# A change to a kernel

A Trainium2 kernel in raw Bass. Each change is traced through the code before it is run; then its result is given, and at the end why.

## The inputs

From the reference program:

~~~python
D_MODEL = 1024
BATCH = 1
SEQ = 128
DEPTH = 2
DEC_BATCH = 1
DEC_SEQ = 2048
PAST_LEN = 256
GRID_W = 64
N_MIXERS = 2
N_ATTN_LAYERS = (DEPTH + 1) // 2
N_MLSTM_LAYERS = DEPTH // 2
HEAD_DIM = 64
N_HEADS = D_MODEL // HEAD_DIM
N_KV_HEADS = N_HEADS // 4
GROUP = N_HEADS // N_KV_HEADS
WINDOW = 128
QBLK = 128
KWIN = QBLK + 2 * WINDOW
ROPE_BASE = 10000.0
ATTN_Q_DIM = N_HEADS * HEAD_DIM
ATTN_KV_DIM = N_KV_HEADS * HEAD_DIM
ATTN_IN_DIM = 2 * ATTN_Q_DIM + 2 * ATTN_KV_DIM
M_HEADS = 8
M_HD = D_MODEL // M_HEADS
M_DIM = M_HEADS * M_HD
M_CHUNK = 64
M_IN_DIM = 5 * M_DIM + 4 * M_HEADS
EPS = 1e-6
kernel_name = 'hybrid_dit_swa_mlstm_step'
_drawn_inputs = setup_inputs
def setup_inputs(seed: int = 0) -> dict:
    key = jax.random.key(seed)
    ks = jax.random.split(key, 24)
    def nrm(k, shape, s):
        return s * jax.random.normal(k, shape, dtype=jnp.float32)
    D = D_MODEL
    i_bias = nrm(ks[19], (N_MLSTM_LAYERS, 2, M_HEADS), 0.1)
    f_bias = 3.0 + nrm(ks[20], (N_MLSTM_LAYERS, 2, M_HEADS), 0.5)
    b_gates = jnp.stack([i_bias[:, 0], f_bias[:, 0], i_bias[:, 1], f_bias[:, 1]], axis=1).reshape(N_MLSTM_LAYERS, 4 * M_HEADS)
    return {
        'x_prompt': nrm(ks[0], (BATCH, SEQ, D), 1.0),
        'x_sample': nrm(ks[1], (DEC_BATCH, DEC_SEQ, D), 1.0),
        'cache_k': nrm(ks[2], (DEC_BATCH, N_ATTN_LAYERS, PAST_LEN, N_KV_HEADS, HEAD_DIM), 1.0),
        'cache_v': nrm(ks[3], (DEC_BATCH, N_ATTN_LAYERS, PAST_LEN, N_KV_HEADS, HEAD_DIM), 1.0),
        'state_C': nrm(ks[4], (DEC_BATCH, N_MLSTM_LAYERS, 2, M_HEADS, M_HD, M_HD), 0.5),
        'state_n': nrm(ks[5], (DEC_BATCH, N_MLSTM_LAYERS, 2, M_HEADS, M_HD), 0.5),
        'state_m': nrm(ks[6], (DEC_BATCH, N_MLSTM_LAYERS, 2, M_HEADS), 0.5),
        'c': nrm(ks[7], (DEC_BATCH, D), 1.0),
        'c_ctx': nrm(ks[8], (D,), 1.0),
        'attn_norm_w': 1.0 + nrm(ks[9], (N_ATTN_LAYERS, D), 0.02),
        'attn_ada_w': nrm(ks[10], (N_ATTN_LAYERS, D, 3 * D), 0.5 * D ** -0.5),
        'attn_ada_b': nrm(ks[11], (N_ATTN_LAYERS, 3 * D), 0.02),
        'attn_w_in': nrm(ks[12], (N_ATTN_LAYERS, D, ATTN_IN_DIM), D ** -0.5),
        'attn_sink': nrm(ks[13], (N_ATTN_LAYERS, N_HEADS), 0.5),
        'attn_w_out': nrm(ks[14], (N_ATTN_LAYERS, ATTN_Q_DIM, D), ATTN_Q_DIM ** -0.5),
        'mlstm_norm_w': 1.0 + nrm(ks[15], (N_MLSTM_LAYERS, D), 0.02),
        'mlstm_ada_w': nrm(ks[16], (N_MLSTM_LAYERS, D, 3 * D), 0.5 * D ** -0.5),
        'mlstm_ada_b': nrm(ks[17], (N_MLSTM_LAYERS, 3 * D), 0.02),
        'mlstm_w_in': nrm(ks[18], (N_MLSTM_LAYERS, D, M_IN_DIM), D ** -0.5),
        'mlstm_b_gates': b_gates,
        'mlstm_w_out': nrm(ks[21], (N_MLSTM_LAYERS, M_DIM, D), M_DIM ** -0.5),
        'final_norm_w': 1.0 + nrm(ks[22], (D,), 0.02),
    }
def setup_inputs(seed=0):
    import zlib
    import numpy as np
    out = dict(_drawn_inputs(seed))
    spreads = {}
    factors = {'state_m': 11.548,
     'attn_norm_w': 2.898,
     'attn_sink': 64.0,
     'final_norm_w': 21.443,
     'cache_k': 8.0,
     'cache_v': 8.0,
     'state_C': 3.294,
     'state_n': 3.922}
    for name, (base, spread) in spreads.items():
        noise = np.random.default_rng([zlib.crc32(name.encode()), seed]).standard_normal(out[name].shape)
        drawn = base * np.exp(spread * noise) if base else spread * noise
        out[name] = __import__('jax').numpy.asarray(drawn.astype(out[name].dtype))
    for name, factor in factors.items():
        out[name] = (out[name] * factor).astype(out[name].dtype)
    return out
~~~

## The kernel

This version passes the check below. Parts that the changes do not touch are left out, as marked.

~~~python
import math
from contextlib import ExitStack
import concourse.bass as bass
from concourse import mybir
F32 = mybir.dt.float32
F32R = mybir.dt.float32r
BF16 = mybir.dt.bfloat16
ALU = mybir.AluOpType
ACT = mybir.ActivationFunctionType
AX = mybir.AxisListType
ds = bass.ds
P = 128
D = 1024
KT = D // P
SAMPLE = 2048
NS = SAMPLE // P
CTX = NS
NT = NS + 1
T = NT * P
PAST = 256
HD = 64
NKV = 4
NHEAD = 16
MH = 8
# ... lines 25 to 27 left out
GROUPS = [(0, 4), (4, 8), (8, 11), (11, 14), (14, 17)]
NG = len(GROUPS)
KLAT = PAST
KREQ = KLAT + SAMPLE
KCOLS = KREQ + P
# ... lines 33 to 52 left out
def at(n):
    return n + 1
class Shelf:
    def __init__(self, nc, base):
        self.nc, self.at = nc, base
# ... lines 58 to 63 left out
def first_stage(E, s_first_lo):
    nc = E.nc
    tiles_only, gate_take, columns, late = (Shelf(nc, E.attn_where + x) for x in (0, 18432, 22528, 32000))
    sem = lambda n: E.semaphore(n)
    s_ident, s_vecrows, s_wmask, s_cond, s_bias = (sem(x) for x in (
        "ident_loaded", "vec_rows_loaded", "window_mask_loaded", "cond_loaded", "bias_rows_loaded"))
    s_raw, s_whi = (sem(x) for x in ("first_w_loaded", "first_w_hi"))
# ... lines 71 to 97 stand in the diff
    grow, gbias = [t[0:2, :] for t in gate_rows], [t[32:34, :] for t in gate_rows]
# ... lines 99 to 107 stand in the diff
    cond_of = lambda n: 1 if n == CTX else 0
    is_gate = lambda n: n % 6 >= 4
# ... lines 110 to 122 stand in the diff
            sp.dma_start(gbias[layer][r:r + 1, :], b[:, 2 * D:3 * D]).then_inc(s_bias, 16)
    def sync(sp, load_sinks):
        for n in range(4):
            load_chunk(sp, n)
# ... lines 127 to 143 stand in the diff
        sp.wait_ge(s_grow, 4)
        sp.dma_start(E.gates_dram[1], grow[1]).then_inc(s_gst, 16)
# ... lines 146 to 167 stand in the diff
            if n == 2:
# ... lines 169 to 171 left out
    def scalar(act):
        with nc.allow_non_contiguous_dma(reason="short vectors"):
            act.dma_start(cnd[:, 0, :], E.a["c"].rearrange("a (p k) -> p (a k)", k=KT)).then_inc(s_cond, 16)
            act.dma_start(cnd[:, 1, :], E.a["c_ctx"].rearrange("(p k) -> p k", k=KT)).then_inc(s_cond, 16)
            act.dma_start(E.ident[:, :], E.a["ident"]).then_inc(s_ident, 16)
            act.dma_start(vecrows[0:8, :], E.a["attn_norm_w"].rearrange("a (k p) -> (a k) p", p=P)).then_inc(s_vecrows, 16)
            act.dma_start(vecrows[8:24, :], E.a["attn_ada_b"][:, 0:2 * D].rearrange("a (k p) -> (a k) p", p=P)).then_inc(s_vecrows, 16)
            act.dma_start(vecrows[24:32, :], E.a["mlstm_norm_w"].rearrange("a (k p) -> (a k) p", p=P)).then_inc(s_vecrows, 16)
# ... lines 180 to 188 stand in the diff
            act.wait_ge(s_x[n % NX], 16 * (n // NX + 1))
            act.activation(junk, xb[n % NX][:, :].rearrange("p (k t) -> p k t", k=KT), ACT.Square, accum_out=ss[:, n:n + 1]).then_inc(s_sq, 1)
            act.wait_ge(s_sq, n + 1)
            act.activation(std[:, n:n + 1], ss[:, n:n + 1], ACT.Sqrt, bias=E.eps[:, 0:1], scale=1.0 / D).then_inc(s_std, 1)
        for n in range(3):
# ... lines 194 to 200 stand in the diff
        for n in range(2):
            act.wait_ge(s_tp, n + 1)
            load(n + NX)
        act.wait_ge(s_mod, 1)
        for n in range(NT):
            act.wait_ge(s_tp, n + 1)
            if 2 <= n and n + NX < NT:
                load(n + NX)
            if n >= 2:
                act.wait_ge(s_lo, n - 1)
# ... lines 211 to 217 left out
    def vector(dve):
# ... lines 219 to 229 left out
        def reciprocal(n):
            dve.wait_ge(s_std, n + 1)
            dve.reciprocal(rs[:, n:n + 1], std[:, n:n + 1]).then_inc(s_rs, 1)
# ... lines 233 to 240 left out
        def gate_row(n):
            layer = n // 6
            dve.wait_ge(s_gsum, gate_no(n) + 1)
            dve.wait_ge(s_bias, 32 * (layer + 1))
            cols = slice((n % 6 - 4) * 512, (n % 6 - 3) * 512)
            dve.tensor_tensor(grow[layer][:, cols], row_bank(n)[0:2, :], gbias[layer][:, cols], ALU.add).then_inc(s_grow, 1)
# ... lines 247 to 259 left out
        def modulate(n):
            dve.wait_ge(s_tp, n + 1)
            if n >= 2:
                dve.wait_ge(s_lo, n - 1)
            c = cond_of(n)
            for k in range(4, KT):
                last = dve.tensor_scalar(htmp[n % 2][:, k, :], hbank[n % 2][1][:, (k - 4) * P:(k - 3) * P],
                                         E.hscale[:, 0, c, k:k + 1], E.hshift[:, 0, c, k:k + 1], ALU.mult, ALU.add)
            last.then_inc(s_hd, 1)
        def low_part(n):
            dve.wait_ge(s_hi, n + 1)
            dve.tensor_tensor(E.h_lo[:, :, n * P:(n + 1) * P], htmp[n % 2][:, :, :],
                              E.h_hi[:, :, n * P:(n + 1) * P], ALU.subtract).then_inc(s_lo, 1)
        dve.wait_ge(s_vec, 1)
# ... lines 274 to 291 stand in the diff
                low_part(n - 1)
            if n + AHEAD < NT:
                reciprocal(n + AHEAD)
# ... lines 295 to 304 stand in the diff
    def turn_of(pe, n):
        layer, c = n // 6, n % 6
        pe.wait_ge(s_row, n + 1)
        if is_gate(n):
            pe.matmul(row_bank(n)[0:2, :], sel[:, :], rows[n % 2][:, :], start=True, stop=True).then_inc(s_gsum, 1)
            return
        if layer == 1:
            pe.wait_ge(s_mod, 1)
        for b in range(4):
            at0 = ((c % 2) * 4 + b) * 2
            ins = pe.matmul(modps[c // 2][:, at0:at0 + 2], rows[n % 2][:, b * P:(b + 1) * P], sel[:, :],
# ... lines 316 to 322 stand in the diff
                pe.wait_ge(s_grow, gate_no(n - 1) + 1)
        elif n >= 2:
            pe.wait_ge(s_row, n - 1)
        for k in range(KT):
            q = k % 4
            ins = pe.matmul(row_bank(n)[32 * q:32 * q + 32, :], silu[:, k, :], ada[n][:, k, :],
                            start=(k < 4), stop=(k >= 4))
        ins.then_inc(s_prod, 1)
# ... lines 331 to 344 stand in the diff
        pe.transpose(vecps[:, 0:48], vecrows, E.ident[0:48, 0:48]).then_inc(s_vec, 1)
# ... lines 346 to 362 stand in the diff
        turn(2)
        chunk(3)
# ... lines 365 to 379 stand in the diff
    S.s_lo, S.s_ha, S.s_hd, S.s_mod, S.s_grow, S.s_gst = s_lo, s_ha, s_hd, s_mod, s_grow, s_gst
    return S
class Projection:
    def __init__(self, E, ctx, tag, blocks_per_iter, buffers=None):
        nc = E.nc
        self.E, self.B = E, blocks_per_iter
        sb = lambda n, s, d=F32: ctx.enter_context(nc.sbuf_tensor(f"{tag}_{n}", s, d))
        sem = lambda n: E.semaphore(f"{tag}_{n}")
# ... lines 388 to 390 left out
        self.s_hi = sem("w_hi_ready")
        self.s_lo = sem("w_lo_ready")
# ... lines 393 to 410 left out
    def act_hi(self, act, n, loads):
        act.wait_ge(self.s_raw, at(loads * 16))
        for half in range(2):
            if half == 0:
                act.wait_ge(self.s_used, at(n))
            else:
                act.wait_ge(self.s_unit, at(n * NG))
            k = slice(4 * half, 4 * half + 4)
            act.copy(self.hi[:, k, :], self.raw[:, k, :]).then_inc(self.s_hi, 1)
    def dve_lo(self, dve, n, halves=(0, 1)):
        for half in halves:
            dve.wait_ge(self.s_hi, at(n * 2 + half + 1))
            k = slice(4 * half, 4 * half + 4)
            dve.tensor_tensor(self.lo[:, k, :], self.raw[:, k, :], self.hi[:, k, :],
                              ALU.subtract).then_inc(self.s_lo, 1)
# ... lines 426 to 428 left out
        E = self.E
# ... lines 430 to 445 left out
def phase_attn(E):
    nc = E.nc
    SWAP = [(p + 16) % 32 for p in range(32)]
    with ExitStack() as ctx:
        sem = lambda n: E.semaphore(n)
# ... lines 451 to 453 left out
        kT = sb("kT", [P, KCOLS])
# ... lines 455 to 466 left out
        k_hi = sb("k_hi", [P, KREQ], F32R)
# ... lines 468 to 474 left out
        J = Projection(E, ctx, "attn", 5, E.first_w)
        s_cs = [sem(f"rotary_loaded{b}") for b in range(2)]
        s_wo = sem("w_out_loaded")
        s_khi, s_klo, s_qhi, s_qlo = (sem(x) for x in ("keys_hi", "keys_lo", "queries_hi", "queries_lo"))
# ... lines 479 to 483 left out
        (s_S, s_nk, s_nm, s_p, s_pT, s_pTA, s_pTB, s_pv, s_sarg, s_es, s_den, s_rd, s_rs, s_gr, s_og, s_ogst) = (
            sem(x) for x in ("scores", "head_sinks", "neg_max", "probs", "probs_turned", "probsT_first_ready",
                             "probsT_second_ready", "pv_done", "sink_minus_max", "sink_exp", "denominator", "recip_den", "recip_spread",
                             "gate_over_den", "o_gated", "o_stored"))
# ... lines 488 to 492 left out
        E.og_tile = lambda t, j: t[:, :, (NT - 1 - j) * P:(NT - j) * P]
# ... lines 494 to 497 left out
        E.w_order = (1, 2, 0, 3, 4, 5, 6, 7)
# ... lines 499 to 501 left out
        ROPES = 3 * NG
# ... lines 503 to 509 stand in the diff
            return P if b == CTX else 4 * P if b in (0, NS - 1) else 5 * P
        def value_tiles(b):
            if b == CTX:
# ... lines 513 to 523 left out
        def scores_of(w):
            pair = E.PS[:, 2 * (w % 2):2 * (w % 2) + 2, :].rearrange("p a n -> p (a n)")
# ... lines 526 to 531 left out
        def keys_part(i):
            if i == NG:
                return slice(0, PAST)
            t0, wl, wc = lat_ctx(i)
            return slice(KLAT + t0, KLAT + t0 + wl)
# ... lines 537 to 549 left out
        E.count_from_one = count_from_one
        S = first_stage(E, J.s_lo)
        with nc.Block() as block:
            @block.sync
            def _(sp):
                def load_sinks():
                    sp.dma_start(sink[:, :], E.a["attn_sink"].partition_broadcast(P)).then_inc(s_const, 16)
# ... lines 557 to 581 left out
                def store(kv, sub):
                    sp.wait_ge(s_scaled, at((kv * 2 + sub + 1) * QUADS))
                    sp.wait_ge(s_og, at(kv * (2 * NT) + (sub + 1) * NT))
                    done = E.s_kept if (kv, sub) == (NKV - 1, 1) else s_ogst
                    sp.dma_start(E.ogT_dram[kv * 2 + sub], gT[:, :]).then_inc(done, 16)
                load_weights(0, 1)
                S.load_chunk(sp, 9)
                S.sync_ropes(sp)
# ... lines 590 to 596 stand in the diff
                        load_weights(kv, 1)
# ... lines 598 to 604 stand in the diff
                        sp.dma_start(kT[:, 0:PAST], E.ckt_dram[:, kv * PAST:(kv + 1) * PAST]).then_inc(s_ckl, 16)
# ... lines 606 to 651 left out
            def _(pool):
# ... lines 653 to 710 left out
                for kv in range(NKV):
                    head(kv, kv == NKV - 1)
            @block.scalar
# ... lines 714 to 723 stand in the diff
                            act.wait_ge(s_release, at(kv * (5 * NG) + NG))
                        ins = act.copy(kT[HD:P, KLAT + t0:KLAT + t0 + wl], kT[0:HD, KLAT + t0:KLAT + t0 + wl])
                        if wc:
                            act.copy(kT[HD:P, KREQ:KREQ + P], kT[0:HD, KREQ:KREQ + P]).then_inc(s_kdup, 1)
                        else:
                            ins.then_inc(s_kdup, 1)
                        if kv == 0:
                            continue
# ... lines 732 to 742 stand in the diff
                        n_lat = min(z, NS) - a
                        src = E.bank[4 + r][:, 0:(z - a) * HD].rearrange("p (t d) -> p t d", d=HD)
                        if n_lat:
                            ins = act.copy(vS[:, VT_LAT + a:VT_LAT + a + n_lat, :], src[:, 0:n_lat, :])
                        if z > NS:
# ... lines 748 to 756 stand in the diff
                        J.act_hi(act, kv * 5 + 2 + 2 * sub, kv * 6 + 4 + 2 * sub)
# ... lines 758 to 810 left out
            def _(dve):
                copy_rows, gate_row, mods = S.vector(dve)
# ... lines 813 to 830 left out
                def head(kv, last):
# ... lines 832 to 835 left out
                    for m, kind in enumerate(kinds):
# ... lines 837 to 873 left out
                        def gate(b):
# ... lines 875 to 885 left out
                            dve.tensor_tensor(g, weighted, g, ALU.mult).then_inc(s_og, 1)
                        def keys_low(i):
                            c = keys_part(i)
                            dve.wait_ge(s_khi, at(kv * (NG + 1) + i + 1))
                            dve.tensor_tensor(k_lo[:, c], kT[:, c], k_hi[:, c], ALU.subtract).then_inc(s_klo, 1)
# ... lines 891 to 894 left out
                        for g in range(NG):
# ... lines 896 to 902 stand in the diff
                                    dve.wait_ge(s_S, at(kv * (2 * NU)))
                                rope_unit(kv, rope, m, HD, kT, KLAT, KREQ, g)
                                if g == 0:
                                    dve.wait_ge(s_ogst, at(kv * 32))
                                dve.tensor_copy(gT[HD:P, tok], unit_bank(kv, m, g)[HD:P, 0:w]).then_inc(s_release, 1)
                                rope += 1
# ... lines 909 to 919 stand in the diff
                                    dve.wait_ge(s_S, at(kv * (2 * NU) + NU))
                                ins = rope_unit(kv, rope, m, P, qT, 0, CTX * P, g)
                                if lat_ctx(g)[2]:
                                    ins.then_inc(s_release, 1)
                                else:
                                    dve.wait_ge(s_cos, at(kv * ROPES + rope + 1))
                                    dve.sem_inc(s_release, 1)
                                rope += 1
# ... lines 928 to 947 stand in the diff
                                    dve.wait_ge(s_vT, at(kv * 4 + 4))
                                    dve.wait_ge(s_nk, at(kv + 1))
                                    if kv == 0:
                                        dve.wait_ge(S.s_gst, 32)
# ... lines 952 to 990 left out
            def _(pe):
                def unit(kv, m, g, k0=0, k1=KT):
                    sub = m // 2 - 1
                    if k0 > 0 or (kv, m) == (0, 0):
                        pass
# ... lines 996 to 1005 stand in the diff
                        elif g == 0:
                            pe.wait_ge(s_pTA, at(kv * (2 * LONG) + LONG))
                            pe.wait_ge(s_pTB, at(kv * (2 * NT) + NT))
                        elif g == 2 and sub == 0:
                            pe.wait_ge(s_kvo, at(kv * 2 + 2))
                        elif g == 3:
                            pe.wait_ge(s_release, at(kv * NB + NG * m + 1))
                        elif g == 4 and sub == 1:
                            pe.wait_ge(s_og, at(kv * (2 * NT) + NT))
                    elif m != 1 and g < 4:
                        pe.wait_ge(s_nm, at(kv * (2 * NU) + (NU if m == 3 else 0) - (2 if g < 2 and (kv or m) else 0)))
                    else:
                        pe.wait_ge(s_release, at(kv * NB + NG * m + g - 3))
                    J.pe_slices(pe, kv * 5 + m, g, unit_bank(kv, m, g), k0, k1)
# ... lines 1020 to 1033 left out
                def attend(kv, sub, after):
# ... lines 1035 to 1037 left out
                    def scores(b):
# ... lines 1039 to 1047 left out
                        k0, k1 = KLAT + max(b - 1, 0) * P, KLAT + min(b + 2, NS) * P
# ... lines 1049 to 1059 left out
                    def turn(b):
                        pe.wait_ge(s_pTA, at((kv * 2 + sub) * LONG + long_before(b)))
                        pe.wait_ge(s_pTB, at(bbase + b))
                        n = len(value_tiles(b))
                        tiles = [(hh, t) for hh in range(2) for t in range(n)]
                        low, high = tiles, tiles[PAIRED:] + tiles[:PAIRED]
                        pe.wait_ge(s_p, at(base + 2 * b + 2))
                        for i, pair in enumerate(zip(low, high)):
                            if i == PAIRED:
                                pe.wait_ge(s_upper, at((kv * 2 + sub) * LONG + long_before(b + 1)))
                            for half, (hh, t) in enumerate(pair):
                                r = slice(half * HD, half * HD + HD)
                                ins = pe.transpose(turned_half(hh * n + t, half), prob[(2 * b + hh) % 4][r, t * P:(t + 1) * P],
                                                   E.ident[r, r])
                            if n == 5 and i == 1:
                                ins.then_inc(s_upper, 1)
                        ins.then_inc(s_pT, 2)
# ... lines 1077 to 1105 left out
                    for s in range(2, NT + 3):
# ... lines 1107 to 1122 left out
                        if s == 3:
                            pe.wait_ge(s_release, at(kv * NB + NG * m + 5))
# ... lines 1125 to 1128 left out
                        if s < NT + 1:
                            turn(s - 1)
                def first_tiles(k, og, w, start=False):
                    for n in range(2):
# ... lines 1133 to 1166 stand in the diff
                            unit(kv, 0, g)
                    for g in range(NG if kv else 0):
                        unit(kv, 1, g)
# ... lines 1170 to 1185 left out
def first_output(E, L, take):
    nc = E.nc
    sem = lambda n: E.semaphore(f"{n}_out0")
    w_lo = E.w_low
    w_hi = E.w_hi
    xb = [take(f"xb{j}_out0", [P, D]) for j in (1, 0)][::-1]
# ... lines 1192 to 1195 left out
    ss, std, rs, gbias = small[:, 0:2], small[:, 2:4], small[:, 4:6], small[0:4 * MH, 6:7]
# ... lines 1197 to 1207 left out
    s_sq, s_std, s_rs, s_xn, s_tp, s_ha, s_hd, s_hi, s_lo = (sem(x) for x in (
# ... lines 1209 to 1211 left out
    s_x = [sem(f"x_loaded{j}") for j in range(2)]
# ... lines 1213 to 1217 left out
    hbank = [E.bank[4:6], E.bank[6:8]]
# ... lines 1219 to 1237 left out
        with nc.allow_non_contiguous_dma(reason="bias column"):
# ... lines 1239 to 1427 left out
    O.s_y, O.s_nat, O.s_flat, O.s_chunks, O.s_consts, O.s_m0, O.s_causal, O.s_rows, O.s_st, O.s_ha, O.s_hd = (
        s_y, s_nat, s_flat, s_chunks, s_consts, s_m0, s_causal, s_rows, s_st, s_ha, s_hd)
# ... lines 1430 to 1434 left out
class GateTiles:
    def __init__(self, E, nat, shelf):
        self.E = E
        tile = lambda name, shape: shelf(f"gt_{name}", shape)
        sem = lambda n: E.semaphore(f"gt_{n}")
# ... lines 1440 to 1445 left out
        self.entry, self.last, self.nlast = (tile(n, [P, 8]) for n in ("entry", "last", "nlast"))
# ... lines 1447 to 1460 left out
    def act_abs(self, act, s_chunks):
        pair = lambda t: t[:, :].rearrange("p (d t) -> p d t", d=2)
# ... lines 1463 to 1495 left out
    def dve(self, dve, s_consts, s_m0, J):
        E = self.E
# ... lines 1498 to 1503 left out
        pair = lambda t: t[:, :].rearrange("p (d t) -> p d t", d=2)
# ... lines 1505 to 1507 left out
        for n, (rows, G, lf, b, U, R) in enumerate(sets):
# ... lines 1509 to 1512 left out
        for rows, G, lf, b, U, R in sets:
# ... lines 1514 to 1516 left out
        for rows, G, lf, b, U, R in sets:
            dve.tensor_tensor(pair(U), part(G, 0), pair(b), ALU.subtract).then_inc(self.s_U, 1)
        for n, (rows, G, lf, b, U, R) in enumerate(sets):
# ... lines 1520 to 1532 left out
        rows = E.bank[2][0:1, :].rearrange("p (x y c) -> p x y c", x=2, c=NS)
# ... lines 1534 to 1557 left out
        def columns(q, bank):
            for d in range(2):
                src = E.bank[bank][:, d * P:(d + 1) * P].rearrange("p (h c) -> p h c", c=NS)
                dve.tensor_copy(stored(q)[:, d], src).then_inc(self.s_done, 1)
# ... lines 1562 to 1572 left out
        E = self.E
# ... lines 1574 to 1580 left out
    def turn(self, pe, bank, t):
        for d in range(2):
            ins = pe.transpose(self.E.bank[bank][:, d * P:(d + 1) * P], t[:, d * P:(d + 1) * P], self.E.ident[:, :])
        return ins
    def pe_entry(self, pe):
        E = self.E
# ... lines 1587 to 1599 left out
        E = self.E
# ... lines 1601 to 1610 left out
class FinalOutput:
    def __init__(self, E):
        self.E = E
        sem = lambda n: E.semaphore(f"{n}_out1")
# ... lines 1615 to 1623 left out
        self.scaled = [slot(E.h_full, 6 + j) for j in range(2)]
        self.xb = [slot(E.h_hi_full, j) for j in range(3)]
# ... lines 1626 to 1628 left out
        self.ss, self.std, self.rs = (E.h_hi_full[:, 0, 2048 + 2 * j:2050 + 2 * j] for j in range(3))
# ... lines 1630 to 1636 left out
        self.s_x = [sem(f"x_loaded{j}") for j in range(3)]
# ... lines 1638 to 1641 left out
        with self.E.nc.allow_non_contiguous_dma(reason="512-byte rows"):
# ... lines 1643 to 1648 left out
        E = self.E
# ... lines 1650 to 1692 left out
        E = self.E
# ... lines 1694 to 1711 left out
        E = self.E
# ... lines 1713 to 1745 left out
        E = self.E
# ... lines 1747 to 1776 left out
def phase_mlstm(E):
# ... lines 1778 to 1780 left out
    with ExitStack() as ctx:
        fixed = Shelf(nc, E.where)
        sb = lambda n, s, d=F32: fixed(f"m_{n}", s, d)
        sem = lambda n: E.semaphore(f"m_{n}")
        E.causal = sb("causal", [P, 2, P])
        E.cols = sb("gate_columns", [P, MH, NT, 3, 2])
        E.decay = sb("decay_factors", [P, 2, MH, NS])
        weights = sb("w_raw", [P, KT, P]), sb("w_hi", [P, KT, P], F32R), sb("w_lo", [P, KT, P], F32R)
        nat = Shelf(nc, fixed.at)
        kT = sb("kT", [P, T])
# ... lines 1791 to 1805 left out
        J = Projection(E, ctx, "mlstm", 5, weights)
# ... lines 1807 to 1833 left out
        E.count_from_one = count_from_one
# ... lines 1835 to 1839 left out
        with nc.Block() as block:
# ... lines 1841 to 2062 left out
            def _(dve):
# ... lines 2064 to 2069 left out
                def head(h, last):
# ... lines 2071 to 2105 left out
                    for s in range(STEPS):
                        if s < NT:
# ... lines 2108 to 2110 left out
                            S = E.bank[s % 2][:, 0:P].unsqueeze(1).to_broadcast([P, 2, P])
# ... lines 2112 to 2145 left out
            def _(pe):
# ... lines 2147 to 2165 left out
                def head(h, last):
                    def unit(u):
                        if u == 0:
                            pe.wait_ge(s_P, at(h * NT))
                        elif u == 2:
                            pe.wait_ge(s_hm, at(h * NT))
                        elif u == 3 and h == 0:
                            pe.wait_ge(L.s_done, 5)
                        elif 4 <= u < 4 + NA:
                            pe.wait_ge(s_relA, at(h * NA + u - 3))
                        elif u >= 4:
                            pe.wait_ge(s_relD, at(h * NG + u - 3 - NA))
                        J.pe_unit(pe, h * 5 + 1 + u // NG, u % NG, E.bank[u % 4])
# ... lines 2179 to 2270 left out
def build(nc, a, outs):
    E = Env()
    E.nc, E.a = nc, a
    (E.out_prompt, E.out_sample, new_k, new_v, E.new_C, E.new_n, E.new_m) = outs
    E.out_prompt = E.out_prompt[0]
    E.out_sample = E.out_sample[0]
    E.new_k = new_k[0, 0].rearrange("s h d -> s (h d)")
    E.new_v = new_v[0, 0].rearrange("s h d -> s (h d)")
    E.cache_v = a["cache_v"][0, 0].rearrange("(t p) h d -> p t (h d)", p=P)
    E.x_tile = lambda n: a["x_sample"][0, ds(n * P, P), :] if not isinstance(n, int) else a["x_sample"][0, n * P:(n + 1) * P, :]
    dram = lambda n, s: nc.dram_tensor(n, s, F32, kind="Internal").ap()
    E.gates_dram = dram("gate_rows", [2, 2, D])
    E.ckt_dram = dram("cached_keys_turned", [P, NKV * PAST])
    E.recip_dram = dram("reciprocals_by_token", [2 * NKV, 3, 2, 4 * P])
    E.ogT_dram = dram("gated_output", [KT, P, T])
    E.x1_dram = dram("layer0_output", [T, D])
    E.gate_dram = dram("gates_by_token", [4 * MH, SAMPLE])
    E.gate_ctx_dram = dram("gates_by_token_ctx", [4 * MH, P])
    E.rows_lat = dram("gate_rows_mlstm", [MH * NS, 4, P])
    E.rows_ctx = dram("gate_rows_mlstm_ctx", [MH, 4, P])
    with ExitStack() as ctx:
        sb = lambda n, s, d=F32: ctx.enter_context(nc.sbuf_tensor(n, s, d))
        E.s_tick = ctx.enter_context(nc.semaphore("tick"))
        E.s_kept = ctx.enter_context(nc.semaphore("last_attention_output_stored"))
# ... lines 2295 to 2298 left out
        E.semaphore = semaphore
        E.from_one = lambda: list(phase_semaphores)
# ... lines 2301 to 2304 left out
        E.start_at_one = start_at_one
# ... lines 2306 to 2311 left out
        E.PS = ctx.enter_context(nc.psum_tensor("psum", [P, 8, 512], F32))
        E.bank = [E.PS[:, b, :] for b in range(8)]
        E.ident = sb("ident", [P, P])
        E.eps = sb("eps", [P, 1])
        E.one = sb("one", [P, 1])
        E.hscale = sb("hscale", [P, 2, 2, KT])
        E.hshift = sb("hshift", [P, 2, 2, KT])
# ... lines 2319 to 2375 left out
~~~

## The check

Each version is built for the chip and then run in the instruction-level simulator with its race detector on. The run must end, and the outputs must be finite and agree with the reference within bounds. A version can fail by a data race, a semaphore race, a deadlock, NaN or inf, wrong values, a read of memory that it has not written, or a refusal by the build. The simulator fills memory that was never written with NaN and refuses most reads of bytes that still belong to an earlier tile.

## Change 1, to the kernel above

~~~diff
--- before.py
+++ after.py
@@ -71,27 +71,26 @@
     s_exp, s_silu, s_sel, s_vec, s_vecs = (sem(x) for x in (
         "cond_exp", "cond_silu", "row_sum_selector", "vec_turned", "vec_copied"))
     s_ck, s_ckt, s_ckc, s_cko = (sem(x) for x in ("ck_loaded", "ck_turned", "ck_copied", "ck_stored"))
-    s_ada = [sem(f"ada_loaded{j}") for j in range(4)]
+    s_ada = [sem(f"ada_loaded{j}") for j in range(6)]
     s_prod, s_row, s_gsum, s_grow, s_gst, s_turned, s_mod = (sem(x) for x in (
         "adaln_products", "adaln_rows", "gate_rows_summed", "gate_rows_ready", "gate_rows_stored",
         "adaln_turned", "mod_vectors"))
     NX = 4
     s_x = [sem(f"x_loaded{j}") for j in range(NX)]
-    s_sq, s_std, s_rs, s_diag, s_tp, s_ha, s_hd, s_hi, s_lo = (sem(x) for x in (
-        "sum_of_squares", "root_mean_square", "rms_reciprocal", "diagonal_ready", "transposed",
+    s_sq, s_std, s_rs, s_xn, s_tp, s_ha, s_hd, s_hi, s_lo = (sem(x) for x in (
+        "sum_of_squares", "root_mean_square", "rms_reciprocal", "tokens_scaled", "transposed",
         "modulated_act", "modulated_dve", "hi_part", "lo_part"))
     xb = [tiles_only(f"xb{j}", [P, D]) for j in range(4)]
     ss, std, rs = (tiles_only(x, [P, NT]) for x in ("ss", "std", "rs"))
     cnd, cnd_e = (tiles_only(x, [P, 2, KT]) for x in ("cnd", "cnd_e"))
-    diag = [tiles_only(f"diag{j}", [P, P]) for j in range(2)]
     htmp = [columns(f"htmp{j}", [P, KT, P]) for j in range(2)]
     pair = [E.arena[:, 3:7, :].rearrange("p a (b m) -> p (a b) m", m=512), late("ada1", [P, KT, 512])[:, :, :]]
-    unborn = [E.h_full[:, :, x * P:(x + 4) * P] for x in (8, 12)]
-    ada = pair + unborn + [pair[j] for j in (0, 1, 0, 1, 0, 1, 1, 1)]
-    used_by = (None, None, None, None, 0, 1, 4, 5, 6, 7, 9, 10)
-    silu = late("silu", [P, KT, 32])
-    vecs = late("vecs", [P, 48])
-    sel = late("sel", [P, 2])
+    unborn = [t[:, :, x * P:(x + 4) * P] for t in (E.h_full, E.h_hi_full) for x in (8, 12)]
+    ada = pair + unborn + [pair[j] for j in (0, 1, 0, 1, 1, 1)]
+    used_by = (None, None, None, None, None, None, 0, 1, 6, 7, 9, 10)
+    silu = columns("silu", [P, KT, 32])
+    vecs = columns("vecs", [P, 48])
+    sel = columns("sel", [P, 2])
     rows = [E.arena[:, 7, j * 512:(j + 1) * 512] for j in range(2)]
     gate_rows = [gate_take("gate_rows_biased", [34, D])[:, :],
                  E.arena[0:34, :, :].rearrange("p a n -> p (a n)")[:, 5 * D + 512:6 * D + 512]]
@@ -99,9 +98,9 @@
     raw, w_hi, w_lo = E.first_w
     vecrows = rows[1][0:48, 0:P]
     junk = E.h_full[:, :, CTX * P:T]
-    ckr = xb[3][:, :].rearrange("p (a h r d) -> p a h r d", a=2, h=NKV, r=2)
-    ckt = E.h_hi_full[:, KT - 1, D:2 * D]
-    modps, vecps = [E.bank[0][:, j * 2 * KT:(j + 1) * 2 * KT] for j in range(2)], E.bank[6]
+    ckr = late("ckr", [P, D])[:, :].rearrange("p (a h r d) -> p a h r d", a=2, h=NKV, r=2)
+    ckt = E.h_hi_full[:, :, CTX * P:T].rearrange("p (h x) t -> p h x t", x=2)
+    modps, vecps = [E.bank[0][:, 480 + j * 2 * KT:480 + (j + 1) * 2 * KT] for j in range(2)], E.bank[6]
     row_bank = lambda n: E.bank[2 + n % 2] if n < 4 else E.bank[2]
     hbank = [E.bank[4:6], E.bank[6:8]]
     x_src = lambda n: E.a["x_prompt"][0] if n == CTX else E.x_tile(n)
@@ -110,13 +109,13 @@
     gate_no = lambda n: 2 * (n // 6) + n % 6 - 4
     turn_no = lambda n: 4 * (n // 6) + n % 6
     AHEAD = 3
-    CHUNK_BEHIND = {5: 4, 8: 5, 11: 6, 14: 7}
+    CHUNK_BEHIND = {5: 4, 7: 5, 10: 6, 13: 7}
     def load_chunk(sp, n):
         layer, c = n // 6, n % 6
         w = E.a["attn_ada_w"] if layer == 0 else E.a["mlstm_ada_w"]
         if used_by[n] is not None:
             sp.wait_ge(s_prod, used_by[n] + 1)
-        sp.dma_start(ada[n], w[0].rearrange("(p k) m -> p k m", k=KT)[:, :, c * 512:(c + 1) * 512]).then_inc(s_ada[n % 4], 16)
+        sp.dma_start(ada[n], w[0].rearrange("(p k) m -> p k m", k=KT)[:, :, c * 512:(c + 1) * 512]).then_inc(s_ada[n % 6], 16)
     def load_bias(sp, layer):
         b = E.a["attn_ada_b"] if layer == 0 else E.a["mlstm_ada_b"]
         for r in range(2):
@@ -127,17 +126,21 @@
         for c0, src in attn_kv_columns(E, 0):
             sp.dma_start(raw[:, :, c0:c0 + HD], src).then_inc(s_raw, 16)
         load_bias(sp, 0)
-        load_sinks()
         load_chunk(sp, 4)
+        for r in range(2):
+            for k in range(2):
+                sp.dma_start(ckr[:, k, :, r, :], E.a["cache_k"][0, 0, k * P:(k + 1) * P]).then_inc(s_ck, 16)
         load_chunk(sp, 5)
-        sp.wait_ge(s_ckc, 1)
-        sp.dma_start(E.ckt_dram, ckt).then_inc(s_cko, 16)
         load_chunk(sp, 6)
         load_chunk(sp, 7)
+        sp.wait_ge(s_ckc, 1)
+        with nc.allow_non_contiguous_dma(reason="512-byte rows"):
+            sp.dma_start(E.ckt_dram.rearrange("p (k t) -> p k t", k=KT), E.h_hi_full[:, :, CTX * P:T]).then_inc(s_cko, 16)
+        load_sinks()
         sp.dma_start(E.wmask[:, :], E.a["window_mask"]).then_inc(s_wmask, 16)
-        load_chunk(sp, 8)
         sp.wait_ge(s_grow, 2)
         sp.dma_start(E.gates_dram[0], grow[0]).then_inc(s_gst, 16)
+        load_chunk(sp, 8)
     def sync_ropes(sp):
         sp.wait_ge(s_prod, 9)
     def sync_last(sp):
@@ -146,22 +149,20 @@
         sp.wait_ge(s_gst, 32)
         sp.wait_ge(s_wmask, 16)
     def gpsimd(pool):
-        def diagonal(n):
+        def scaled(n):
             pool.wait_ge(s_rs, n + 1)
-            if n >= 2:
-                pool.wait_ge(s_tp, n - 1)
             settle(E, pool)
-            pool.tensor_scalar(diag[n % 2][:, :], E.ident[:, :], rs[:, n:n + 1], None, ALU.mult).then_inc(s_diag, 1)
-        pool.wait_ge(s_ident, 16)
-        diagonal(0)
-        diagonal(1)
+            x = xb[n % NX][:, :]
+            pool.tensor_scalar(x, x, rs[:, n:n + 1], None, ALU.mult).then_inc(s_xn, 1)
+        scaled(0)
+        scaled(1)
         E.count_from_one(pool)
         for n in range(NT):
             if n + 2 < NT:
-                diagonal(n + 2)
+                scaled(n + 2)
             pool.wait_ge(s_ha, n + 1)
             pool.wait_ge(s_hd, n + 1)
-            if n == 8:
+            if n == CTX:
                 pool.wait_ge(s_cko, 16)
             settle(E, pool)
             pool.tensor_copy(E.h_hi[:, :, n * P:(n + 1) * P], htmp[n % 2][:, :, :]).then_inc(s_hi, 1)
@@ -180,9 +181,6 @@
             act.dma_start(vecrows[32:48, :], E.a["mlstm_ada_b"][:, 0:2 * D].rearrange("a (k p) -> (a k) p", p=P)).then_inc(s_vecrows, 16)
         act.wait_ge(s_cond, 32)
         act.activation(cnd_e[:, :, :], cnd[:, :, :], ACT.Exp, scale=-1.0).then_inc(s_exp, 1)
-        for r in range(2):
-            for k in range(2):
-                act.dma_start(ckr[:, k, :, r, :], E.a["cache_k"][0, 0, k * P:(k + 1) * P]).then_inc(s_ck, 16)
         def load(n):
             act.dma_start(xb[n % NX][:, :], x_src(n)).then_inc(s_x[n % NX], 16)
         def stats(n):
@@ -194,7 +192,6 @@
             load(n)
         act.wait_ge(s_silu, 2)
         stats(0)
-        act.wait_ge(s_ckt, 2)
         load(3)
         stats(1)
         stats(2)
@@ -274,18 +271,19 @@
         dve.tensor_copy(vecs[:, :], vecps[:, 0:48]).then_inc(s_vecs, 1)
         copy_rows(0)
         copy_rows(1)
-        for h in range(2):
-            dve.wait_ge(s_ckt, h + 1)
-            v = ckt.rearrange("p (h t) -> p h t", h=NKV)[:, :, h * P:(h + 1) * P]
-            ins = dve.tensor_copy(v, E.bank[4 + h][:, :].rearrange("p (h t) -> p h t", h=NKV))
-        ins.then_inc(s_ckc, 1)
-        for n in range(AHEAD):
-            reciprocal(n)
+        reciprocal(0)
+        reciprocal(1)
         copy_rows(2)
+        reciprocal(2)
         copy_rows(3)
         dve.wait_ge(s_vecs, 1)
         mods(0)
         dve.wait_ge(s_mod, 1)
+        def cached_keys():
+            for x in range(2):
+                dve.wait_ge(s_ckt, x + 1)
+                ins = dve.tensor_copy(ckt[:, :, x, :], E.bank[1 + 2 * x][:, :].rearrange("p (h t) -> p h t", h=NKV))
+            ins.then_inc(s_ckc, 1)
         for n in range(NT):
             modulate(n)
             if n >= 1:
@@ -295,10 +293,13 @@
             if n == 3:
                 dve.wait_ge(s_whi, 1)
                 dve.tensor_tensor(w_lo[:, :, :], raw[:, :, :], w_hi[:, :, :], ALU.subtract).then_inc(s_first_lo, 2)
+            if n == 6:
+                gate_row(4)
+                cached_keys()
+            if n == 8:
+                gate_row(5)
             if n + 1 in CHUNK_BEHIND:
                 copy_rows(CHUNK_BEHIND[n + 1])
-            if n in (6, 9):
-                gate_row(CHUNK_BEHIND[n - 1])
         low_part(NT - 1)
         copy_rows(8)
         return copy_rows, gate_row, mods
@@ -316,7 +317,7 @@
                             start=True, stop=True)
         ins.then_inc(s_turned, 1)
     def chunk_of(pe, n):
-        pe.wait_ge(s_ada[n % 4], 16 * (n // 4 + 1))
+        pe.wait_ge(s_ada[n % 6], 16 * (n // 6 + 1))
         if n >= 5:
             pe.wait_ge(s_row, n)
             if is_gate(n - 1):
@@ -331,14 +332,13 @@
     def tensor(pe, first_keys):
         chunk, turn = (lambda n: chunk_of(pe, n)), (lambda n: turn_of(pe, n))
         def transposes(n):
-            pe.wait_ge(s_diag, n + 1)
-            pe.wait_ge(s_x[n % NX], 16 * (n // NX + 1))
+            pe.wait_ge(s_xn, n + 1)
             if n >= 2:
                 pe.wait_ge(s_ha, n - 1)
                 pe.wait_ge(s_hd, n - 1)
             for k in range(KT):
-                last = pe.matmul(hbank[n % 2][k // 4][:, (k % 4) * P:(k % 4 + 1) * P],
-                                 xb[n % NX][:, k * P:(k + 1) * P], diag[n % 2][:, :], start=True, stop=True)
+                last = pe.transpose(hbank[n % 2][k // 4][:, (k % 4) * P:(k % 4 + 1) * P],
+                                    xb[n % NX][:, k * P:(k + 1) * P], E.ident[:, :])
             last.then_inc(s_tp, 1)
         pe.wait_ge(s_ident, 16)
         pe.wait_ge(s_vecrows, 64)
@@ -346,17 +346,10 @@
         pe.wait_ge(s_silu, 5)
         chunk(0)
         chunk(1)
-        pe.wait_ge(s_ck, 64)
-        for t in range(2):
-            for h in range(NKV):
-                ins = pe.transpose(E.bank[4 + t][:, h * P:(h + 1) * P],
-                                   ckr[:, t, h, :, :].rearrange("p r d -> p (r d)"), E.ident[:, :])
-            ins.then_inc(s_ckt, 1)
         pe.wait_ge(s_sel, 1)
         turn(0)
         chunk(2)
         turn(1)
-        pe.wait_ge(s_ckc, 1)
         pe.wait_ge(s_vecs, 1)
         transposes(0)
         transposes(1)
@@ -365,15 +358,23 @@
         turn(3)
         for t in range(2, NT):
             transposes(t)
+            if t - 1 in CHUNK_BEHIND:
+                turn(CHUNK_BEHIND[t - 1])
+            if t == 6:
+                pe.wait_ge(s_ck, 64)
+                pe.wait_ge(s_row, 4)
+                for x in range(2):
+                    for h in range(NKV):
+                        ins = pe.transpose(E.bank[1 + 2 * x][:, h * P:(h + 1) * P],
+                                           ckr[:, x, h, :, :].rearrange("p r d -> p (r d)"), E.ident[:, :])
+                    ins.then_inc(s_ckt, 1)
+            if t == 8:
+                pe.wait_ge(s_ckc, 1)
+            if t >= 8:
+                g, third = divmod(t - 8, 3)
+                first_keys(g, 3 * third, min(3 * third + 3, KT))
             if t in CHUNK_BEHIND:
                 chunk(CHUNK_BEHIND[t])
-            if t - 1 in CHUNK_BEHIND:
-                turn(CHUNK_BEHIND[t - 1])
-            if t == 7:
-                first_keys(0)
-            if t == 12:
-                pe.wait_ge(s_row, 4)
-                first_keys(1)
     S = Env()
     S.sync, S.sync_ropes, S.sync_last, S.load_chunk, S.load_bias = sync, sync_ropes, sync_last, load_chunk, load_bias
     S.gpsimd, S.scalar, S.vector, S.tensor, S.chunk_of, S.turn_of = gpsimd, scalar, vector, tensor, chunk_of, turn_of
@@ -503,7 +504,7 @@
         NB = 5 * NG
         def unit_bank(kv, m, g):
             if kv == 0 and m < 2:
-                return E.bank[((1, 3, 6, 7, 4), (1, 3, 0, 2, 1))[m][g]]
+                return E.bank[((1, 3, 0, 6, 7), (1, 3, 0, 7, 1))[m][g]]
             return E.bank[(4, 5, 7, 4, 6)[g] if kinds[m] == "g" else (0, 2, 1, 3)[(g + (NG if m == 1 else 0)) % 4]]
         kv_columns = lambda kv: attn_kv_columns(E, kv)
         def width(b):
@@ -590,7 +591,6 @@
                 rotary(0, 0, 0)
                 rotary(0, 0, 1)
                 S.load_bias(sp, 1)
-                S.load_chunk(sp, 10)
                 for kv in range(NKV):
                     last = kv == NKV - 1
                     if kv:
@@ -598,7 +598,6 @@
                     for g in range(2, NG):
                         rotary(kv, 0, g)
                     if kv == 0:
-                        S.load_chunk(sp, 11)
                         sp.wait_ge(S.s_gst, 16)
                     sp.wait_ge(s_S, at(kv * (2 * NU)))
                     with nc.allow_non_contiguous_dma(reason="rows of one head"):
@@ -714,10 +713,14 @@
             def _(act):
                 S.scalar(act)
                 act.wait_ge(s_ready, 1)
+                J.act_hi(act, 1, 3)
+                S.load_chunk(act, 10)
                 for kv in range(NKV):
                     for g in range(NG):
-                        if g == 3:
+                        if g == 3 and kv:
                             J.act_hi(act, kv * 5 + 1, kv * 6 + 3)
+                        if g == 3 and kv == 0:
+                            S.load_chunk(act, 11)
                         t0, wl, wc = lat_ctx(g)
                         act.wait_ge(s_rope, at(kv * ROPES + g + 1))
                         if wc:
@@ -732,11 +735,7 @@
                         act.wait_ge(s_kdup, at(kv * NG + g + 1))
                         act.copy(k_hi[:, keys_part(g)], kT[:, keys_part(g)]).then_inc(s_khi, 1)
                     if kv == 0:
-                        act.wait_ge(S.s_grow, 4)
                         act.wait_ge(S.s_gst, 16)
-                        act.wait_ge(s_kdup, at(NG))
-                        for g in range(NG):
-                            act.copy(k_hi[:, keys_part(g)], kT[:, keys_part(g)]).then_inc(s_khi, 1)
                     act.wait_ge(s_pv, at(kv * (2 * NT)))
                     for r, (a, z) in enumerate(VGROUPS):
                         act.wait_ge(s_vT, at(kv * 4 + r + 1))
@@ -748,9 +747,15 @@
                             ins = act.copy(vS[:, VT_REQ:VT_REQ + 1, :], src[:, CTX - a:CTX - a + 1, :])
                         ins.then_inc(s_vS, 1)
                     act.wait_ge(s_kvst, at(kv * 32))
+                    if kv == 0:
+                        act.wait_ge(S.s_grow, 4)
                     act.wait_ge(s_vT, at(kv * 4 + 4))
                     act.copy(kvout[:, 0, :], E.bank[7][:, 0:HD]).then_inc(s_kvo, 1)
                     act.copy(kvout[:, 1, :], E.bank[6][:, 0:HD]).then_inc(s_kvo, 1)
+                    if kv == 0:
+                        act.wait_ge(s_kdup, at(NG))
+                        for g in range(NG):
+                            act.copy(k_hi[:, keys_part(g)], kT[:, keys_part(g)]).then_inc(s_khi, 1)
                     act.wait_ge(s_ckl, at(kv * 16 + 16))
                     act.copy(k_hi[:, keys_part(NG)], kT[:, keys_part(NG)]).then_inc(s_khi, 1)
                     for sub in range(2):
@@ -896,7 +901,7 @@
                             t0, t1 = GROUPS[g]
                             w = (t1 - t0) * P
                             tok = slice(t0 * P, t1 * P)
-                            if g == NG - 1 and kind != "g":
+                            if g == NG - 1 and kind != "g" and (kv or m):
                                 J.dve_lo(dve, kv * 5 + m + 1)
                             if kind == "kv":
                                 if g == 0:
@@ -909,11 +914,12 @@
                                 if g == NG - 1 and kv:
                                     keys_low(0)
                                     keys_low(1)
-                                if kv == 0 and g == 2:
+                                if kv == 0 and g < 2:
+                                    J.dve_lo(dve, 1, (g,))
+                                if kv == 0 and g == 1:
                                     copy_rows(9)
-                                if kv == 0 and g == 3:
+                                if kv == 0 and g == 4:
                                     mods(1)
-                                if kv == 0 and g == 4:
                                     copy_rows(10)
                             elif kind == "q":
                                 if g == 0 and m == 3:
@@ -928,20 +934,15 @@
                                 if m == 1 and g < 3 and kv:
                                     keys_low(2 + g)
                                 if m == 1 and kv == 0:
-                                    if g in (0, 2):
+                                    if g in (1, 3):
                                         gate_row(10 + g // 2)
-                                    if g == 1:
+                                    if g == 2:
                                         copy_rows(11)
-                                    if g == 3:
-                                        keys_low(0)
-                                        keys_low(1)
-                                    if g == 4:
-                                        for i in range(2, NG):
-                                            keys_low(i)
                             else:
                                 if g == 0:
                                     if m == 2:
-                                        keys_low(NG)
+                                        for i in range(0 if kv == 0 else NG, NG + 1):
+                                            keys_low(i)
                                     for i in range(QPARTS):
                                         queries_low(i)
                                 if g == 0 and m == 2:
@@ -996,10 +997,7 @@
                     elif (kv, m) == (0, 1):
                         if g == 2:
                             pe.wait_ge(S.s_mod, 2)
-                        elif g == 3:
-                            pe.wait_ge(S.s_grow, 4)
-                        else:
-                            pe.wait_ge(s_release, at(NG + 1 if g == 4 else g + 1))
+                        pe.wait_ge(s_release, at((1, 2, 3, NG, NG + 1)[g]))
                     elif kinds[m] == "g":
                         if g == 0 and sub == 0:
                             pe.wait_ge(s_vS, at(kv * 3 + 3))
@@ -1133,34 +1131,33 @@
                         for half in range(2):
                             pe.matmul(E.bank[2 * n + half][:, :], og[n][:, k, :], w[:, k, half * 512:half * 512 + 512],
                                       start=start, stop=False)
-                def first_keys(g):
-                    if g == 0:
+                def first_keys(g, k0=0, k1=KT):
+                    if k0 == 0:
                         pe.wait_ge(s_ready, 1)
-                    pe.wait_ge(S.s_lo, GROUPS[g][1])
-                    unit(0, 0, g)
+                        pe.wait_ge(S.s_lo, GROUPS[g][1])
+                    unit(0, 0, g, k0, k1)
                 S.tensor(pe, first_keys)
                 S.chunk_of(pe, 8)
                 pe.wait_ge(S.s_ha, NS)
                 pe.wait_ge(S.s_hd, NS)
-                first_keys(2)
+                first_keys(3)
                 S.turn_of(pe, 8)
                 S.chunk_of(pe, 9)
-                first_keys(3)
+                first_keys(4)
+                unit(0, 1, 0)
                 S.turn_of(pe, 9)
-                pe.wait_ge(S.s_ha, NT)
-                pe.wait_ge(S.s_hd, NT)
-                first_keys(4)
                 S.chunk_of(pe, 10)
-                unit(0, 1, 0)
+                unit(0, 1, 1)
                 S.turn_of(pe, 10)
-                unit(0, 1, 1)
+                unit(0, 1, 2)
                 S.chunk_of(pe, 11)
-                unit(0, 1, 2)
-                S.turn_of(pe, 11)
                 values_turned(0)
                 unit(0, 1, 3)
+                S.turn_of(pe, 11)
+                unit(0, 1, 4)
+                pe.wait_ge(s_release, at(NG + 4))
                 keys_turned(0)
-                unit(0, 1, 4)
+                pe.wait_ge(S.s_grow, 4)
                 for kv in range(NKV):
                     if kv:
                         for g in range(1, NG):
~~~

### Trace

1. Hunks in order.
 - Setup: `s_ada` grows to six; `s_diag` becomes `s_xn`. `diag` is dropped, and `ada`/`used_by` are redrawn over `h_full` and `h_hi_full`. `silu`, `vecs`, `sel` move to `columns`, and `ckr` to `late`. `ckt` becomes the CTX tile of `h_hi_full`; `modps` moves to bank 0 columns 480:512.
 - `CHUNK_BEHIND` is retimed and `load_chunk` uses `n % 6`.
 - SP: `ckr` loads and the `ckt` store are reordered; chunk 8 goes after the gate store.
 - Pool scales `xb` in place and waits `s_cko` at CTX.
 - ACT loses the `ckr` loads and the `s_ckt` wait.
 - DVE: `cached_keys` at n=6; gate rows at 6 and 8.
 - PE: real transposes, cached keys into banks 1 and 3, `first_keys` in thirds.
 - Attention: `unit_bank` for kv 0 becomes (1,3,0,6,7)/(1,3,0,7,1). Chunks 10 and 11 load from ACT, `act_hi(1)` comes early, and `k_hi`/`keys_low` for kv 0 come later. DVE chunk work, PE waits and final PE order change.

2. Space: `columns` begins at 22528. Two `htmp` take 8192 (30720), `silu` 1024 (31744), `vecs` 192 (31936), `sel` 8 (31944). `late` begins at 32000, so there is room. `late` holds 16384 + 4096, ending at 52480. The attention tiles over these ranges are in omitted lines.

3. Are the ada buffers free in time? `used_by` for 6..11 is 0,1,6,7,9,10, the previous user of pair[0,1,0,1,1,1] each time. Semaphore values: chunk 4 waits `s_ada[4]` ≥ 16, chunk 10 waits 32; chunks 6..9 wait 32 on indices 0..3. Chunks 4 and 5 lie in `h_hi_full` tiles 8..15. Pool writes tile 8 after `s_ha` 9, hence after transposes(8); chunk(4) is issued at t=5 and chunk(5) at t=7. TensorE matmuls complete in program order, so both are done.

4. In-place scaling: does Pool overwrite `xb` under ACT's Square? `s_rs` n+1 follows `s_std`, which follows `s_sq`, which follows `s_x`. PE waits `s_xn`; the reload waits `s_tp`. Pool, SBUF to SBUF, is legal. The transpose computes x·rs turned, the same quantity as the diagonal product.

5. Cached keys: `ckr` has four loads of 16 and PE waits 64. Bank 3 held row 3, closed by `pe.wait_ge(s_row, 4)`; bank 1 is unused before. DVE copies to `ckt[:, :, x, :]`, tile index h*2+x. The DRAM column is (h*2+x)*128+t = h*256+x*128+t, the layout read at `kv * PAST`. The CTX tile is overwritten only after `pool.wait_ge(s_cko, 16)`. `pe.wait_ge(s_ckc, 1)` precedes key unit 0 in bank 1.

6. Deadlock in the first stage? PE t=6: transposes(6), turn(4), cached keys. DVE n=6: modulate, low_part(5), gate_row(4), cached_keys, then copy_rows(5), which needs chunk(5) at PE t=7. transposes(7) needs `s_hd` 6, posted at n=5, so PE arrives. DVE n=8 needs turn(5), issued at t=8. DVE n=9 needs chunk 6 at t=10, and transposes(10) needs `s_hd` 9, posted at n=8. DVE n=12 needs chunk 7 at t=13, the same pattern. The chain moves.

7. Slices: t=8..16 gives g 0,1,2 with k ranges 0:3, 3:6, 6:8. Unit (0,0,2) accumulates in bank 0 from t=14 through 16. Does a `modps` matmul clear its written bits midway? turn(7) is issued at t=14 before slice 0:3; turn(8) comes after `first_keys(3)`. The group is intact, and its 384 columns do not reach 480.

8. Banks 6 and 7: `first_keys(3)` is in bank 6, last used by transposes(15). `pe.wait_ge(S.s_ha, NS)` and the `s_hd` wait free it. `first_keys(4)` waits `s_lo` 17, which implies tile 16 was read from banks 4 and 5. unit(0,1,3) in bank 7 waits release 5. `keys_turned(0)` comes after release NG+4.

9. Attention order for kv 0: ACT `act_hi(1)` half 1 waits for five key units. PE reaches `first_keys(4)` after turn(8) and chunk(9), needing only copy_rows(8). DVE g=0 posts release 1, then `dve_lo` half 0; g=1 does half 1, then copy_rows(9). PE goes unit(0,1,0), turn(9), chunk(10). ACT's chunk 10 load waits product 10, and its chunk 11 load waits product 11; neither needs later ACT work. DVE m=1, g=4 needs `act_hi(2)`. ACT gets there through `keys_turned` and `s_grow` 4, both reached after q3 and gate_row(11). No cycle is visible.

10. Bank 0 after this change: is the DVE read of unit (0,0,2) ordered against the AdaLN turns? The reads are `rope_unit(kv, rope, m, HD, kT, ...)` and `dve.tensor_copy(gT[HD:P, tok], unit_bank(kv, m, g)[HD:P, 0:w])` at m=0, g=2, columns 0:384 of bank 0 on DVE. turn(8) writes `modps[1]` in bank 0, but chunk(9) follows it and copy_rows(9) precedes g=2 on DVE, so that pair is ordered.

11. turn(9): layer 1, c=3, writes `modps[1]` with four 128-partition matmuls in bank 0. Its waits are `s_row` 10, posted by copy_rows(9) after g=1, and `s_mod` 1, long met. unit(0,1,0) before it needs release 1 and the `dve_lo` halves of g=0 and g=1, not release 3. Nothing makes PE wait for release 3. In the other direction, `mods(1)` is what needs all turns, and it stands at g=4, after the g=2 reads. The printed code therefore has PE writing columns of bank 0 with nothing ordering it against DVE reading other columns of that bank in the same quadrants. Earlier, key unit 2 was in bank 6, and bank 0's query unit waited `s_mod` 2.

12. Does the disjoint column range save it? The Trainium skill's PSUM page says two engines on one bank and quadrant collide even at different addresses. Timing may hide it: unit(0,1,0) runs a full projection unit on PE before turn(9), while DVE may finish its g=2 reads. That is duration, not a wait. The body of `rope_unit` is omitted; no printed line gives it a wait on turn(9).

13. Remaining: unit(0,1,2) in bank 0 waits `s_mod` 2 and release 3. unit(0,1,4) in bank 1 waits NG+1. `keys_low` waits `s_khi` for each part. The ACT writes of `vS` now wait only for the first gate store; their placement is omitted, so no fault is claimed.

14. Weighing: counts, space and progress close. The one open place is bank 0, shared by `modps` and key unit 2, between turn(9) on PE and the g=2 reads on DVE. It is a possible rather than certain overlap, since a long projection unit stands between. The forecast is a PSUM bank conflict, with considerable doubt.

Verdict before the run: it fails with a data race (chance of passing: 47 in 100).

### Result

The version failed with a data race.

~~~text
PsumBankConflict: PSUM bank conflict (core 0): DVE READ(psum) and the earlier PE WRITE(psum) both use PSUM bank 0, partitions 0-31, and nothing orders them: the earlier instruction is PE instruction #403 and engine DVE is only synchronized with PE instructions through #375.
Prior Instruction I-8579 :  PE Matmult out=[dt.float32@psum_set+510:[[4096, 128], [1, 2]]] in=[dt.float32@sel_85_set:[[2, 128], [1, 2]], dt.float32@arena_51_set+8064:[[8192, 128], [1, 128]]] start_tensor_calc=True stop_tensor_calc=True tile_size=(128, 128) tile_position=(0, 0)  update:S[adaln_turned]++1
Current Instruction I-4221 : DVE StreamShuffle out=[dt.float32@arena_51_set+5120:[[8192, 64], [1, 384]]] in=[dt.float32@psum_set:[[4096, 64], [1, 384]]] mask=(16, 17, 18, 19, 20, 21, 22, 23, 24, 25, 26, 27, 28, 29, 30, 31, 0, 1, 2, 3, 4, 5, 6, 7, 8, 9, 10, 11, 12, 13, 14, 15)  update:S[shuffled]++1
~~~

## Trying a fix

Step 11 found it. `psum_set+510` is the last pair of `modps[1]`, written by turn(9), PE #403; the StreamShuffle reads key unit 2, columns 0:384 of bank 0. DVE knows PE only through #375. Turn(9) must wait for release 3, posted after those reads.

~~~diff
--- before.py
+++ after.py
@@ -1146,4 +1146,5 @@
                 first_keys(4)
                 unit(0, 1, 0)
+                pe.wait_ge(s_release, at(3))
                 S.turn_of(pe, 9)
                 S.chunk_of(pe, 10)
~~~

Release 3 is posted by the g=2 `dve.tensor_copy`, behind the shuffle on DVE, so turn(9) then follows the bank 0 reads. No cycle: reaching g=2 needs key units and chunk(9), both earlier on PE; `mods(1)` and copy_rows(10) come at g=4. `at(3)` matches unit(0,1,2)'s own wait. The main risk is a second fault hidden behind the first, perhaps in the moved `silu` and `sel` or in left-out attention tiles. Chance of passing: 77 in 100.

The patched version passed the check.

The pass confirms that the missing wait was the fault found and that the feared second fault did not show in this check; the patched version was not run on a chip. The patch cures the fault: `turn(9)` now follows the g = 2 reads of bank 0. The body of `rope_unit` is left out, so that all its reads of bank 0 end before release 3 rests on the passing check. It gives up the overlap of those reads with `turn(9)` and the PE work behind it, while key unit 2 stays in bank 0.

## Why change 1 failed

The rule that decides the case is in the message and in the Trainium skill's PSUM page: two engines on one bank and quadrant, with nothing that orders them, conflict even at different columns. Before the change, key unit 2 lay in bank 6, and the first query unit in bank 0 waited for `s_mod` 2. A run on a chip could go wrong when the accesses overlap in time, with an error and wrong data; this was not run.

The trace in hindsight. The forecast of the change was right, by the right cause. Step 11 decided it, and step 10 correctly cleared `turn(8)` through `copy_rows(9)`. The message settles step 12's doubt: the omitted `rope_unit` body supplies no ordering, and the intervening projection unit is no wait.

Step 13 is false where it says the `vS` writes "now wait only for the first gate store": the printed lines also wait for `s_pv` and for `s_vT` at `kv * 4 + r + 1`. The step claimed no fault there.

To carry over. When a change moves a PSUM tile into a bank that is also used for something else, list the accesses that different engines make to a shared 32-partition quadrant of that bank, and find, for each pair, a wait that orders the two; disjoint columns and a long unit in between order nothing.
